# A change to a kernel

A Trainium2 kernel in Tile. Each change is traced through the code before it is run; then its result is given, and at the end why.

## The inputs

From the reference program:

~~~python
D_MODEL = 1024
BATCH = 1
SEQ = 512
DEPTH = 2
N_HEADS = 16
HEAD_DIM = D_MODEL // N_HEADS
N_KV_HEADS = 4
GROUP = N_HEADS // N_KV_HEADS
ROT_DIM = HEAD_DIM // 4
ROPE_THETA = 500000.0
WINDOW = 128
BLOCK = 128
CONV_WIDTH = D_MODEL
CONV_K = 3
D_FF = -(-8 * D_MODEL // (3 * 256)) * 256
Q_W = N_HEADS * HEAD_DIM
KV_W = N_KV_HEADS * HEAD_DIM
IN_COLS = Q_W + 2 * KV_W + 3 * CONV_WIDTH + 2 * D_MODEL
RMS_EPS = 1e-6
NEG_INF = -1e30
kernel_name = "hybrid_gated_swa_shortconv_encoder"
_drawn_inputs = setup_inputs
def setup_inputs(seed: int = 0) -> dict:
    key = jax.random.key(seed)
    ks = jax.random.split(key, 16)
    f32 = jnp.float32
    def nrm(k, shape, fan_in):
        return jax.random.normal(k, shape, f32) * (fan_in ** -0.5)
    def gain(k):
        return 1.0 + 0.05 * jax.random.normal(k, (DEPTH, D_MODEL), f32)
    return {
        "x": jax.random.normal(ks[0], (BATCH, SEQ, D_MODEL), f32),
        "g_pre_mix": gain(ks[1]),
        "w_in": nrm(ks[2], (DEPTH, D_MODEL, IN_COLS), D_MODEL),
        "attn_sink": 0.5 * jax.random.normal(ks[3], (DEPTH, N_HEADS), f32),
        "conv_w": nrm(ks[4], (DEPTH, CONV_K, CONV_WIDTH), CONV_K),
        "w_attn_proj": nrm(ks[5], (DEPTH, Q_W, D_MODEL), Q_W),
        "w_conv_proj": nrm(ks[6], (DEPTH, CONV_WIDTH, D_MODEL), CONV_WIDTH),
        "w_out": nrm(ks[7], (DEPTH, D_MODEL, D_MODEL), D_MODEL),
        "g_post_mix": gain(ks[8]),
        "g_pre_ffn": gain(ks[9]),
        "w_gate": nrm(ks[10], (DEPTH, D_MODEL, D_FF), D_MODEL),
        "w_up": nrm(ks[11], (DEPTH, D_MODEL, D_FF), D_MODEL),
        "w_down": nrm(ks[12], (DEPTH, D_FF, D_MODEL), D_FF),
        "g_post_ffn": gain(ks[13]),
    }
def setup_inputs(seed=0):
    import zlib
    import numpy as np
    out = dict(_drawn_inputs(seed))
    spreads = {}
    factors = {'attn_sink': 8.0}
    for name, (base, spread) in spreads.items():
        noise = np.random.default_rng([zlib.crc32(name.encode()), seed]).standard_normal(out[name].shape)
        drawn = base * np.exp(spread * noise) if base else spread * noise
        out[name] = __import__('jax').numpy.asarray(drawn.astype(out[name].dtype))
    for name, factor in factors.items():
        out[name] = (out[name] * factor).astype(out[name].dtype)
    return out
~~~

## The kernel

This version passes the check below. Parts that the changes do not touch are left out, as marked.

~~~python
from contextlib import ExitStack
import numpy as np
import concourse.bass as bass
import concourse.tile as tile
from concourse import mybir
from concourse.masks import make_identity
from concourse._compat import with_exitstack
F32 = mybir.dt.float32
F32R = mybir.dt.float32r
BF16 = mybir.dt.bfloat16
AF = mybir.ActivationFunctionType
ALU = mybir.AluOpType
P = 128
D = 1024
T = 512
KT = D // P
NT = T // P
DEPTH = 2
HEADS = 16
HD = 64
KV = 4
GROUP = HEADS // KV
ROT = HD // 4
DFF = 2816
FT = DFF // P
EPS = 1e-6
AHEAD = 5
FAR = 8
LEAD = 12
NEG = -1e30
THETA = 500000.0
# ... lines 32 to 54 left out
SWAP = [(i + ROT // 2) % ROT if i < ROT else i for i in range(32)]
@with_exitstack
def encoder(ctx: ExitStack, tc: tile.TileContext, a, out):
    nc = tc.nc
    cp = ctx.enter_context(tc.tile_pool(name="cp", bufs=1))
    wp = ctx.enter_context(tc.tile_pool(name="wp", bufs=1))
    up = ctx.enter_context(tc.tile_pool(name="up", bufs=1))
    sp = ctx.enter_context(tc.tile_pool(name="sp", bufs=1))
    pp = ctx.enter_context(tc.tile_pool(name="pp", bufs=8, space=bass.MemoryType.PSUM))
    E = mybir.EngineType
    def in_order(*engines):
        return tc.manual_schedule(engines=set(engines))
    names = {}
    def nm(s):
        names[s] = names.get(s, -1) + 1
        return f"{s}_{names[s]}"
    def bank():
        return pp.tile([P, 512], F32, tag="bank", name=nm("bank"))
    def unit(shape, dtype=F32R):
        return up.tile(shape, dtype, tag="u4", bufs=22, name=nm("u4"))
    def t4(shape, dtype=F32):
        return sp.tile(shape, dtype, tag="t4", bufs=6, name=nm("t4"))
    def t2(shape, dtype=F32):
        return sp.tile(shape, dtype, tag="t2", bufs=6, name=nm("t2"))
    def small(n, s="sm"):
        return sp.tile([P, n], F32, tag=s, bufs=4, name=nm(s))
    ident = cp.tile([P, P], F32, name="ident")
    make_identity(nc, ident)
    half = cp.tile([P, 1], F32, name="half")
    nc.vector.memset(half, -0.5)
    tab = cp.tile([P, 2 * T + 3 * P], F32, name="tab")
    cos, sin, mask = tab[:, :T], tab[:, T : 2 * T], tab[:, 2 * T :]
    sink = cp.tile([P, DEPTH * HEADS], F32, name="sink")
    cw = cp.tile([P, DEPTH, 3, KT], F32, name="cw")
    cw_rows = sp.tile([DEPTH * 3 * KT, P], F32, tag="t2", bufs=6, name="cw_rows")
    def load_constants():
        nc.sync.dma_start(tab, a["tab"])
        nc.sync.dma_start(sink, a["attn_sink"].rearrange("l h -> (l h)").partition_broadcast(P))
        nc.sync.dma_start(cw_rows, a["conv_w"].rearrange("l j (c p) -> (l j c) p", p=P))
    def taps():
        pt = bank()
        rows = DEPTH * 3 * KT
        nc.tensor.transpose(pt[:, :rows], cw_rows, ident[:rows, :rows])
        nc.vector.tensor_copy(cw.rearrange("p l j c -> p (l j c)"), pt[:, :rows])
    xd = [tc.dram_tile([T, D], F32, name=f"xd{i}") for i in range(2 * DEPTH - 1)]
    def split_w(raw, h, lo, eng=nc.vector):
        nc.scalar.copy(h, raw)
        eng.tensor_tensor(out=lo, in0=raw, in1=h.bitcast(F32), op=ALU.subtract)
    def split_by_dma(h, lo, src):
        nc.scalar.copy(h, src)
        nc.scalar.activation(lo, src, AF.Copy, scale=-1.0)
        nc.gpsimd.dma_start(out=lo.bitcast(F32), in_=src, accum_op=ALU.add)
    def raw_tile():
        return wp.tile([P, 1024], F32, tag="raw", bufs=3, name=nm("raw"))
    def load_cols(w, c0, n, k0=0):
        raw = raw_tile()
        k = 1024 // n
        nc.sync.dma_start(
            raw.rearrange("p (k c) -> p k c", k=k),
            w[k0 * P : (k0 + k) * P, c0 : c0 + n].rearrange("(k p) c -> p k c", p=P),
        )
        return raw
    def hl_tile():
        return wp.tile([P, 2, 512], F32R, tag="hl", bufs=8, name=nm("hl"))
    def split_cols(raw, n):
        tiles = []
        for hf in range(2):
            hl = hl_tile()
            split_w(raw[:, hf * 512 : hf * 512 + 512], hl[:, 0], hl[:, 1])
            tiles.append(hl.rearrange("p a (k c) -> p a k c", c=n))
        per = 512 // n
        return lambda part, k: tiles[k // per][:, part, k % per]
    def w_cols(w, c0):
        return split_cols(load_cols(w, c0, P), P)
    def w_rows(w, k, resident):
        raw = raw_tile()
        nc.sync.dma_start(raw, w[k * P : (k + 1) * P, :])
        halves = []
        for hf in range(2):
            hl = unit([P, 2, 512]) if resident else hl_tile()
            split_w(raw[:, hf * 512 : hf * 512 + 512], hl[:, 0], hl[:, 1])
            halves.append(hl)
        return halves
    def mm3(acc, wh, wl, xh, xl, first, last, goes_on=False):
        nc.tensor.matmul(acc, wh, xl, start=first, stop=False, skip_group_check=goes_on)
        nc.tensor.matmul(acc, wl, xh, start=False, stop=False, skip_group_check=goes_on)
        nc.tensor.matmul(acc, wh, xh, start=False, stop=last, skip_group_check=goes_on)
    def gemm_steps(w, c0, xs):
        hl = w_cols(w, c0)
        acc = bank()
        for k in range(KT):
            mm3(acc, hl(0, k), hl(1, k), xs(k, 0), xs(k, 1), k == 0, k == KT - 1)
            yield
        return acc
    def run(steps):
        while True:
            try:
                next(steps)
            except StopIteration as e:
                return e.value
    def gemm(w, c0, xs):
        return run(gemm_steps(w, c0, xs))
    def gemm_half(accs, hls, xs, h):
        ts = slice(h * 256, h * 256 + 256)
        for acc, hl in zip(accs, hls):
            for k in range(KT):
                mm3(acc[:, ts], hl(0, k), hl(1, k), xs(k, 0)[:, ts], xs(k, 1)[:, ts], k == 0, k == KT - 1)
    def split_to(h, lo, src):
        nc.scalar.copy(h, src)
        nc.vector.tensor_tensor(out=lo, in0=src, in1=h.bitcast(F32), op=ALU.subtract)
    def g_tile(g):
        t = t4([P, D])
        nc.sync.dma_start(t, g.partition_broadcast(P))
        return t
    def rstd(ss):
        v = small(1, "v")
        nc.vector.tensor_scalar(v, ss, EPS, None, op0=ALU.add)
        return inv_sqrt(v)
    def inv_sqrt(v):
        r = small(1, "r")
        nc.gpsimd.tensor_tensor(out=r, in0=v, in1=half, op=ALU.pow)
        return r
    def square_sum(src, n):
        junk = t2([P, n], BF16)
        s = small(1, "ss")
        nc.scalar.activation(junk, src, AF.Square, scale=1.0 / 32.0, accum_out=s)
        return s
    def scale_rows(x, r, g):
        nc.vector.scalar_tensor_tensor(x, x, r, g, op0=ALU.mult, op1=ALU.mult)
    def pre_norm(x, g, xs):
        r = rstd(square_sum(x, D))
        nc.vector.scalar_tensor_tensor(xs, x, r, g, op0=ALU.mult, op1=ALU.mult)
    def turn(t, xs, hT):
        ts = slice(t * P, (t + 1) * P)
        for hf in range(2):
            pt = bank()
            for j in range(4):
                nc.tensor.transpose(
                    pt[:, j * P : (j + 1) * P], xs[:, (4 * hf + j) * P : (4 * hf + j + 1) * P], ident
                )
            ks = slice(4 * hf, 4 * hf + 4)
            split_to(hT[:, 0, ks, ts], hT[:, 1, ks, ts], pt.rearrange("p (k c) -> p k c", k=4))
    def post_norm(accs, x, g, f, store=None):
        cs = [slice(hf * 512, hf * 512 + 512) for hf in range(2)]
        with in_order(E.DVE):
# ... lines 200 to 207 left out
            for c in cs[::-1] if store else [slice(0, D)]:
                nc.vector.scalar_tensor_tensor(x[:, c], f[:, c], r, x[:, c], op0=ALU.mult, op1=ALU.add)
                if store:
                    store(c)
    def down(w, n, keep, act, after, turned, ahead=lambda: None):
        accs = [[bank() for _ in range(2)] for _ in range(NT)]
        def step(t, k, hf, hl, ak):
            ts = slice(t * P, (t + 1) * P)
            mm3(accs[t][hf], ak[0][:, ts], ak[1][:, ts], hl[:, 0], hl[:, 1], k == 0, k == n - 1)
        for k in range(n - keep):
            halves, ak = w_rows(w, k, False), act(k)
            for t in range(NT):
                for hf in range(2):
                    step(t, k, hf, halves[hf], ak)
        kept = [(act(k), w_rows(w, k, True)) for k in range(n - keep, n)]
        ahead()
        for t in range(NT):
            for hf in range(2):
                for i, (ak, halves) in enumerate(kept):
                    step(t, n - keep + i, hf, halves[hf], ak)
                if hf == 0 and t > 1:
                    turned(t - 2)
            after(t, accs[t])
    def h_tile():
        return up.tile([P, 2, KT, T], F32R, tag="h", bufs=1, name=nm("h"))
    def xs_of(hT):
        return lambda k, part: hT[:, part, k, :]
    TH = T // 2
    KH = KT // 2
    def row_of(op, k):
        n = KH // len(op)
        return op[k // n][:, :, k % n]
    def put_parts(op, src, split, cs=slice(0, TH)):
        n = KH // len(op)
        for i, x in enumerate(op):
            split(x[:, 0, :, cs], x[:, 1, :, cs], src[:, i * n : i * n + n])
    class Mixed:
        def __init__(self, hT):
            self.part = {
                (i, j): tuple(hT[:, part, i * KH : i * KH + KH, j * TH : j * TH + TH] for part in range(2))
                for i in range(2) for j in range(2)
            }
            whole = lambda i, j: [hT[:, :, i * KH : i * KH + KH, j * TH : j * TH + TH]]
            self.ops = {1: whole(0, 0), 2: whole(1, 0), 3: whole(1, 1), 7: whole(0, 1)}
        def op(self, p):
            return self.ops[p]
        def sums(self):
            def whole(i, j):
                h, lo = (x.bitcast(F32) for x in self.part[i, j])
                x = t4([P, KH, TH])
                nc.vector.tensor_tensor(out=x, in0=h, in1=lo, op=ALU.add)
                return x
            def put(p, x):
                if p not in self.ops:
                    self.ops[p] = [unit([P, 2, KH // 2, TH]) for _ in range(2)]
                put_parts(self.ops[p], x, split_to)
            x12 = whole(0, 1)
            x11 = whole(0, 0)
            nc.vector.tensor_tensor(out=x11, in0=x11, in1=x12, op=ALU.subtract)
            put(5, x11)
            x22 = whole(1, 1)
            nc.vector.tensor_tensor(out=x12, in0=x22, in1=x12, op=ALU.subtract)
            nc.vector.scalar_tensor_tensor(x22, x22, -1.0, x11, op0=ALU.mult, op1=ALU.subtract)
            put(6, x22)
            put(7, x12)
            x21 = whole(1, 0)
            nc.vector.scalar_tensor_tensor(x21, x22, -1.0, x21, op0=ALU.mult, op1=ALU.subtract)
            put(4, x21)
    class Rights:
        def __init__(self):
            self.h = up.tile([P, 4, 2, KH, TH], F32R, tag="h", bufs=1, name=nm("h"))
            self.ops = {p: [self.h[:, i]] for i, p in enumerate((1, 2, 3, 5))}
            self.x = {}
        def op(self, p):
            if p not in self.ops:
                self.ops[p] = [unit([P, 2, KH // 2, TH]) for _ in range(2)]
            return self.ops[p]
        def full(self, name):
            if name not in self.x:
                self.x[name] = unit([P, KH, TH], F32)
            return self.x[name]
        def turn(self, t, xs):
            cs = slice(t % 2 * P, t % 2 * P + P)
            pts = []
            for hf in range(2):
                pt = bank()
                for j in range(4):
                    nc.tensor.transpose(
                        pt[:, j * P : (j + 1) * P], xs[:, (4 * hf + j) * P : (4 * hf + j + 1) * P], ident
                    )
                pts.append(pt.rearrange("p (k c) -> p k c", k=KH))
            if t < 2:
                for p, name, pt in ((1, "11", pts[0]), (2, "21", pts[1])):
                    x = self.full(name)[:, :, cs]
                    nc.scalar.copy(x, pt)
                    self.put(p, x, cs)
                return
            x11, x22, x12 = (self.full(n)[:, :, cs] for n in ("11", "22", "12"))
            nc.vector.tensor_tensor(out=x11, in0=x11, in1=pts[0], op=ALU.subtract)
            self.put(5, x11, cs)
            nc.scalar.copy(x22, pts[1])
            nc.vector.tensor_tensor(out=x12, in0=x22, in1=pts[0], op=ALU.subtract)
        def put(self, p, src, cs):
            put_parts(self.op(p), src, split_by_dma if p in (7, 4) else split_to, cs)
        def sums(self, t):
            cs = slice(t % 2 * P, t % 2 * P + P)
            x11, x21, x22, x12 = (self.full(n)[:, :, cs] for n in ("11", "21", "22", "12"))
            self.put(3, x22, cs)
            nc.vector.scalar_tensor_tensor(x22, x22, -1.0, x11, op0=ALU.mult, op1=ALU.subtract)
            self.put(6, x22, cs)
            self.put(7, x12, cs)
            nc.vector.scalar_tensor_tensor(x21, x22, -1.0, x21, op0=ALU.mult, op1=ALU.subtract)
            self.put(4, x21, cs)
    class Pair:
        wide = False
        by_dma = ()
        def __init__(self, r, w0, c0, w1, c1):
            self.r, self.at = r, ((w0, c0), (w1, c1))
            self.raw, self.hl, self.done, self.halves = [None, None], {}, set(), 0
        def load(self, n, raw):
            self.raw[n] = raw
            w, c = self.at[n]
            nc.sync.dma_start(
                raw.rearrange("p (k c) -> p k c", k=KT), w[:, c : c + P].rearrange("(k p) c -> p k c", p=P)
            )
        def need(self, p):
            if self.raw[0] is None:
                self.load(0, raw_tile())
            if self.raw[1] is None and p not in (2, 1):
                self.load(1, unit([P, 1024], F32))
        def prep(self, p):
            if p in self.done:
                return
            if p == 3:
                self.prep(6)
            self.done.add(p)
            self.need(p)
            l11, l12 = self.raw[0][:, :512], self.raw[0][:, 512:]
            if p not in (2, 1):
                l21, l22 = self.raw[1][:, :512], self.raw[1][:, 512:]
            if p == 5:
                self.sums = [t2([P, 512]) for _ in range(2)]
            add = lambda out, x, y: nc.vector.tensor_tensor(out=out, in0=x, in1=y, op=ALU.add)
            if p == 2:
                src = l12
            elif p == 1:
                src = l11
            elif p == 4:
                src = l22
            elif p == 5:
                src = self.sums[0]
                add(src, l21, l22)
            elif p == 6:
                src = self.sums[1]
                add(src, self.sums[0], l11)
            elif p == 3:
                src = self.sums[0]
                add(src, self.sums[1], l12)
            else:
                src = self.sums[1]
                add(src, l11, l21)
            hl = hl_tile()
            if p in self.by_dma:
                split_by_dma(hl[:, 0], hl[:, 1], src)
            else:
                split_w(src, hl[:, 0], hl[:, 1])
            self.hl[p] = hl.rearrange("p a (k c) -> p a k c", c=P)
        def product(self, p):
            if p in (2, 5) and self.wide:
                acc = bank()
                if p == 2:
                    self.b = acc
                else:
                    self.c = acc
            elif p == 2:
                two = bank()
                self.a, self.b = two[:, :TH], two[:, TH:]
            elif p == 5:
                self.c = bank()[:, :TH]
            elif p == 1:
                if self.wide:
                    self.a = bank()
                self.v = t4([P, 4, TH])
                self.out0, self.out1 = (self.v[:, i : i + 2].rearrange("p a t -> p (a t)") for i in (2, 0))
            acc = self.b if p == 2 else self.c if p in (5, 3) else self.a
            hl, op, new = self.hl.pop(p), self.r.op(p), p in (2, 1, 5)
            for k in range(KH):
                x = row_of(op, k)
                if self.wide:
                    nc.tensor.matmul(
                        acc.rearrange("p (a t) -> p a t", a=2), hl[:, 0, k], x,
                        start=new and k == 0, stop=False, skip_group_check=True,
                    )
                    nc.tensor.matmul(
                        acc[:, :TH], hl[:, 1, k], x[:, 0], start=False, stop=k == KH - 1, skip_group_check=True
                    )
                else:
                    mm3(acc, hl[:, 0, k], hl[:, 1, k], x[:, 0], x[:, 1], new and k == 0, k == KH - 1, not new)
            if p == 2:
                return
            v0, v1, v2, v3 = (self.v[:, i] for i in range(4))
            if p == 1:
                self.total(v0, self.a)
                self.plus(v2, v0, self.b)
            elif p == 5:
                self.total(v1, self.c)
            elif p in (6, 3):
                if p == 6:
                    self.total(v0, self.a)
                self.halves += 1
                if self.halves == 2:
                    self.plus(v3, v0, self.c)
                    self.first()
            elif p == 7:
                if self.wide:
                    nc.vector.tensor_tensor(out=v1, in0=self.a[:, TH:], in1=v1, op=ALU.add)
                nc.vector.scalar_tensor_tensor(v1, self.a[:, :TH], -1.0, v1, op0=ALU.mult, op1=ALU.subtract)
            elif p == 4:
                if self.wide:
                    self.total(v0, self.a)
                    self.a = v0
                self.second()
        def total(self, v, acc):
            if self.wide:
                nc.scalar.copy(v, acc[:, TH:])
                nc.vector.tensor_tensor(out=v, in0=acc[:, :TH], in1=v, op=ALU.add)
            else:
                nc.scalar.copy(v, acc)
        def plus(self, out, x, acc):
            nc.vector.tensor_tensor(out=out, in0=acc[:, :TH], in1=x, op=ALU.add)
            if self.wide:
                nc.vector.tensor_tensor(out=out, in0=acc[:, TH:], in1=out, op=ALU.add)
        def first(self):
            pass
        def second(self):
            pass
    EARLY = 5
    READY = 3
    def orders(n, early):
        after = {1: 2, 6: 1, 7: 6, 4: 7, 3: 5}
        seq, at, opened = [], {}, 0
        def free(i, p):
            before = after.get(p)
            if before is None:
                return True
            if (i, before) not in at:
                return False
            return p == 1 or len(seq) - at[i, before] >= 3
        for i in range(early):
            seq += [(i, 2), (i, 1)]
            at[i, 2], at[i, 1] = len(seq) - 2, len(seq) - 1
        for i, p in ((0, 5), (1, 5)) if early < 3 else ((0, 5), (1, 5), (2, 5), (0, 3), (1, 3)):
            at[i, p] = len(seq)
            seq.append((i, p))
        opened = early
        while len(seq) < 7 * n:
            left = [i for i in range(opened) if (i, 4) not in at]
            pick = next(
                ((i, p) for i in left for p in (5, 6, 3, 7, 4) if (i, p) not in at and free(i, p) and (p != 4 or (i, 3) in at)), None
            )
            if opened < n and (len(left) < 2 or pick is None):
                for p in (2, 1):
                    at[opened, p] = len(seq)
                    seq.append((opened, p))
                opened += 1
                continue
            if pick is None:
                pick = next((i, p) for i in left for p in (5, 6, 3, 7, 4) if (i, p) not in at)
            at[pick] = len(seq)
            seq.append(pick)
        return seq
    def run_pairs(pairs, seq, before=lambda n: None):
        for n, (i, p) in enumerate(seq):
            before(n)
            for j, q in seq[n : n + 2 * AHEAD]:
                pairs[j].need(q)
            for j, q in seq[n : n + FAR]:
                if q in pairs[j].by_dma:
                    pairs[j].prep(q)
            for j, q in seq[n : n + AHEAD]:
                pairs[j].prep(q)
            pairs[i].product(p)
    hT = h_tile()
    g = t4([P, D])
    normed = [t4([P, D]) for _ in range(NT)]
    xsrc = a["x"]
    seq, gate_seq = orders(FT, EARLY), orders(KT, 2)
    for l in range(DEPTH):
        w_in = a["w_in"][l]
        xs = xs_of(hT)
        def rope(acc):
            r1, r2 = t2([P, T]), t2([P, T])
            nc.vector.stream_shuffle(r2, acc, SWAP)
            nc.vector.tensor_tensor(out=r1, in0=acc, in1=cos, op=ALU.mult)
            nc.vector.tensor_tensor(out=r2, in0=r2, in1=sin, op=ALU.mult)
            nc.vector.tensor_tensor(out=r1, in0=r1, in1=r2, op=ALU.add)
            return r1
        lo_p, hi_p = slice(0, HD), slice(HD, P)
        kk = []
        def key_tile(acc):
            kr = rope(acc)
            for own, other in ((lo_p, hi_p), (hi_p, lo_p)):
                u = unit([P, 2, T])
                nc.scalar.copy(u[own, 0], kr[own])
                nc.scalar.copy(u[other, 0], kr[own])
                for to in (own, other):
                    nc.vector.tensor_tensor(out=u[to, 1], in0=kr[own], in1=u[own, 0].bitcast(F32), op=ALU.subtract)
                kk.append(u)
        vv = [unit([P, 2, KV, 2, HD]) for _ in range(2)]
        va = [None] * NT
        def value_product(t, ks=range(KT)):
            if ks[0] == 0:
                va[t] = bank()[:, : KV * HD]
            ts = slice(t * P, (t + 1) * P)
            for k in ks:
                h = hv[k // 4]
                mm3(va[t], xs(k, 0)[:, ts], xs(k, 1)[:, ts], h(0, k % 4), h(1, k % 4), k == 0, k == KT - 1)
        def value_split(t):
            dst = vv[t // 2][:, t % 2]
            split_to(dst[:, :, 0], dst[:, :, 1], va[t].rearrange("p (g d) -> p g d", g=KV))
        def value_tile(t):
            value_product(t)
            value_split(t)
        if l == 0:
            with in_order(E.PE, E.Activation, E.DVE, E.Pool, E.SP):
                idle = bank()
                def warm(n):
                    for _ in range(n):
                        nc.tensor.transpose(idle[:, :P], ident, ident)
                warm(30)
                raws = []
                for t in range(NT):
                    nc.sync.dma_start(normed[t], a["x"][t * P : (t + 1) * P, :])
                    if t == 0:
                        nc.sync.dma_start(g, a["g_pre_mix"][0].partition_broadcast(P))
# ... lines 543 to 589 left out
        for acc in ka:
            key_tile(acc)
        qs = [None] * KT
        def query_tile(n):
            acc = yield from gemm_steps(w_in, Q0 + n * P, xs)
            qr = rope(acc)
            u = unit([P, 2, T])
            for i, (own, other) in enumerate(((lo_p, hi_p), (hi_p, lo_p))):
                nc.scalar.copy(u[own, i], qr[own])
                nc.vector.tensor_tensor(out=u[other, i], in0=qr[own], in1=u[own, i].bitcast(F32), op=ALU.subtract)
            qs[n] = u
        def blocks(b):
            return max(b - 1, 0), min(b + 1, NT - 1)
# ... lines 603 to 645 left out
        def weights(at, n):
            pt = bank()
            for i, p in enumerate(at["p"]):
                nc.tensor.transpose(pt[:, i * P : (i + 1) * P], p[:, n * P : (n + 1) * P], ident)
            hl = t4([P, 2, T], F32R)
            split_to(hl[:, 0], hl[:, 1], pt)
            at["hl"] = hl
        def values(at, n):
# ... lines 654 to 658 left out
            v = vv[kb // 2][:, kb % 2, g].rearrange("p a d -> p (a d)")
            for part in range(2):
                nc.tensor.matmul(
                    o, v, hl[:, 1 - part], start=n == 0 and part == 0, stop=kb == hi_b and part == 1
                )
            if kb < hi_b:
                return
            ov = o.rearrange("p (n i c) -> p n i c", n=2, i=2)
            tmp = t2([P, 2, P])
            r = t2([P, 2, P])
            with in_order(E.Activation, E.DVE):
                nc.scalar.copy(tmp[lo_p], ov[hi_p, :, 0])
                nc.scalar.copy(tmp[hi_p], ov[lo_p, :, 1])
                nc.vector.tensor_tensor(out=r[hi_p], in0=ov[hi_p, :, 1], in1=tmp[hi_p], op=ALU.add)
                nc.vector.tensor_tensor(out=r[lo_p], in0=ov[lo_p, :, 0], in1=tmp[lo_p], op=ALU.add)
            for n in range(2):
                u = qs[2 * g + n]
                split_to(u[:, 0, b * P : (b + 1) * P], u[:, 1, b * P : (b + 1) * P], r[:, n])
        cy = [None] * KT
        held = {}
        def conv_job(c, which):
            if which == 0:
                acc = yield from gemm_steps(w_in, CX0 + c * P, xs)
                cx = t2([P, T])
                nc.scalar.copy(cx, acc)
                held["cx"] = cx
            elif which == 1:
                acc = yield from gemm_steps(w_in, CC0 + c * P, xs)
                u = t2([P, T + 2])
                nc.gpsimd.memset(u[:, 0:1], 0.0)
                nc.gpsimd.memset(u[:, T + 1 : T + 2], 0.0)
                nc.vector.tensor_tensor(out=u[:, 1 : T + 1], in0=acc, in1=held["cx"], op=ALU.mult)
                y = t2([P, T])
                nc.scalar.activation(y, u[:, :T], AF.Copy, scale=cw[:, l, 0, c : c + 1])
                for j in (1, 2):
                    nc.vector.scalar_tensor_tensor(
                        y, u[:, j : j + T], cw[:, l, j, c : c + 1], y, op0=ALU.mult, op1=ALU.add
                    )
                held["y"] = y
            else:
                acc = yield from gemm_steps(w_in, CB0 + c * P, xs)
                y = held["y"]
                nc.vector.tensor_tensor(out=y, in0=acc, in1=y, op=ALU.mult)
                u = unit([P, 2, T])
                split_to(u[:, 0], u[:, 1], y)
                cy[c] = u
        yc = [None] * KT
        def conv_proj(m):
            acc = yield from gemm_steps(a["w_conv_proj"][l], m * P, lambda k, part: cy[k][:, part])
            if m % 2 == 0:
                held["yc"] = unit([P, 2, T], F32)
            yc[m] = held["yc"][:, m % 2]
            nc.scalar.copy(yc[m], acc)
        def products():
            for c in range(KT):
                if 2 + c < KT:
                    yield from query_tile(2 + c)
                for i in range(3):
                    yield from conv_job(c, i)
            for m in range(KT):
                yield from conv_proj(m)
        units = [{"unit": (g, b)} for g in range(KV) for b in range(NT)]
        pieces = [[lambda: scores(units[0], 0)], [lambda: (scores(units[0], 2), softmax(units[0]))], [], [], []]
        behind = None
        for i, at in enumerate(units):
            lo_b, hi_b = blocks(at["unit"][1])
            ahead = units[i + 1] if i + 1 < len(units) else None
            for n in range(hi_b - lo_b + 1):
                first, second = [], []
                if behind:
                    second.append(lambda f=behind: values(*f))
                if ahead and n == 0:
                    first.append(lambda ahead=ahead: scores(ahead, 0))
                second.append(lambda at=at, n=n: weights(at, n))
                if ahead and n == 0:
                    second.append(lambda ahead=ahead: (scores(ahead, 2), softmax(ahead)))
                pieces += [first, second]
                behind = (at, n)
        pieces += [[], [lambda: values(*behind)]]
        for n in range(2):
            run(query_tile(n))
        steps = products()
        total, done = (KT - 2 + 4 * KT) * KT, 0
        for _ in range(LEAD):
            next(steps)
        total -= LEAD
        for i, piece in enumerate(pieces):
            for f in piece:
                f()
            while done * len(pieces) < total * (i + 1):
                next(steps, None)
                done += 1
        run(steps)
        mix, ya = [None] * KT, [None] * KT
        mixed = Mixed(hT)
        class Gates(Pair):
            by_dma = (4,)
            def first(self):
                nc.scalar.activation(self.out0, self.out0, AF.Sigmoid)
                nc.vector.tensor_tensor(out=self.out0, in0=self.out0, in1=ya[self.m], op=ALU.mult)
            def second(self):
                m, out = self.m, self.out1
                nc.scalar.activation(out[:, :TH], self.a, AF.Sigmoid, scale=-1.0)
                nc.scalar.activation(out[:, TH:], out[:, TH:], AF.Sigmoid)
                nc.vector.tensor_tensor(out=out, in0=out, in1=yc[m], op=ALU.mult)
                nc.vector.tensor_tensor(out=out, in0=out, in1=self.out0, op=ALU.add)
                u = unit([P, 2, T])
                split_to(u[:, 0], u[:, 1], out)
                mix[m] = u
        gates = []
        for m in range(KT):
            gates.append(Gates(mixed, w_in, GA0 + m * P, w_in, GB0 + m * P))
            gates[m].m = m
        mixed.sums()
        for m in range(KT):
            acc = gemm(a["w_attn_proj"][l], m * P, lambda k, part: qs[k][:, part])
            if m % 2 == 0:
                held["ya"] = t4([P, 2, T]) if m < KT // 2 else unit([P, 2, T], F32)
            ya[m] = held["ya"][:, m % 2]
            nc.scalar.copy(ya[m], acc)
        run_pairs(gates, gate_seq)
        r = Rights()
        gpo, gpr = g_tile(a["g_post_mix"][l]), g_tile(a["g_pre_ffn"][l])
        src, dst = xsrc, xd[2 * l]
        normed2 = [None] * NT
        def after_mix(t, accs):
            x, f = t4([P, D]), t4([P, D])
            nc.sync.dma_start(x, src[t * P : (t + 1) * P, :])
            post_norm(accs, x, gpo, f)
            nc.sync.dma_start(dst[t * P : (t + 1) * P, :], x)
            pre_norm(x, gpr, f)
            normed2[t] = f
            if t == 1:
                for p in (2, 1):
                    pairs[READY].prep(p)
        act = [None] * FT
        class Gated(Pair):
            def first(self):
                nc.scalar.activation(self.out0, self.out0, AF.Silu)
            def second(self):
                f = self.f
                if f % 2 == 0:
                    held["act"] = unit([P, 2, T], F32)
                out = act[f] = held["act"][:, f % 2]
                nc.vector.scalar_tensor_tensor(
                    out[:, :TH], self.a, -1.0, self.out0[:, :TH], op0=ALU.mult, op1=ALU.mult
                )
                nc.gpsimd.tensor_tensor(out=out[:, TH:], in0=self.v[:, 1], in1=self.out0[:, TH:], op=ALU.mult)
        pairs = []
        for f in range(FT):
            pairs.append(Gated(r, a["w_gate"][l], f * P, a["w_up"][l], f * P))
            pairs[f].f = f
            if READY <= f < EARLY:
                pairs[f].by_dma = (2, 1)
            if f >= EARLY:
                pairs[f].by_dma, pairs[f].wide = (4, 2), True
        def ahead():
            for i in range(READY):
                pairs[i].load(0, raw_tile())
            pairs[0].load(1, unit([P, 1024], F32))
            for i in range(READY, EARLY):
                pairs[i].load(0, unit([P, 1024], F32))
            pairs[1].load(1, unit([P, 1024], F32))
            for i, p in seq[: 2 * READY]:
                pairs[i].prep(p)
        with in_order(E.Pool):
            down(
                a["w_out"][l], KT, 5, lambda k: (mix[k][:, 0], mix[k][:, 1]), after_mix,
                lambda t: r.turn(t, normed2[t]), ahead,
            )
            for p in (2, 1):
                pairs[READY + 1].prep(p)
        xsrc = dst
        def turn_rest(n):
            if n == 1:
                r.turn(2, normed2[2])
                pairs[0].prep(5)
            if n == 2 * EARLY - 2:
                r.turn(3, normed2[3])
                pairs[1].prep(5)
                r.sums(2)
                r.sums(3)
        run_pairs(pairs, seq, turn_rest)
        last = l == DEPTH - 1
        gpo = g_tile(a["g_post_ffn"][l])
        if not last:
            hT = h_tile()
            gpr = g_tile(a["g_pre_mix"][l + 1])
        src, dst = xsrc, out if last else xd[2 * l + 1]
        normed = [None] * NT
        def after_ffn(t, accs):
            x, f = t4([P, D]), t4([P, D])
            nc.sync.dma_start(x, src[t * P : (t + 1) * P, :])
            if last:
                ts = slice(t * P, (t + 1) * P)
                post_norm(accs, x, gpo, f, lambda c: (nc.scalar if c.start else nc.sync).dma_start(dst[ts, c], x[:, c]))
                return
            post_norm(accs, x, gpo, f)
            nc.sync.dma_start(dst[t * P : (t + 1) * P, :], x)
            pre_norm(x, gpr, f)
            normed[t] = f
        def turned(t):
            if not last:
                turn(t, normed[t], hT)
        def parts_of(k):
            u = unit([P, 2, T])
            split_to(u[:, 0], u[:, 1], act[k])
            return u[:, 0], u[:, 1]
        down(a["w_down"][l], FT, 6, parts_of, after_ffn, turned)
        xsrc = dst
_INS = [
    "x", "g_pre_mix", "w_in", "attn_sink", "conv_w", "w_attn_proj", "w_conv_proj", "w_out",
    "g_post_mix", "g_pre_ffn", "w_gate", "w_up", "w_down", "g_post_ffn",
]
def kernel(**inputs):
    import concourse.bacc as bacc
    from concourse.bass_utils import run_bass_kernel_spmd as run
    nc = bacc.Bacc("TRN2", target_bir_lowering=False, num_devices=1)
    arrays, aps = {}, {}
    for name in _INS:
# ... lines 879 to 882 left out
        aps[name] = nc.dram_tensor(f"in_{name}_dram", v.shape, mybir.dt.from_np(v.dtype), kind="ExternalInput").ap()
    tab = shape_constants()
    arrays["tab_dram"] = tab
    aps["tab"] = nc.dram_tensor("tab_dram", tab.shape, F32, kind="ExternalInput").ap()
    out = nc.dram_tensor("out_0_dram", (T, D), F32, kind="ExternalOutput").ap()
# ... lines 888 to 892 left out
~~~

## The check

Each version is built for the chip and then run in the instruction-level simulator with its race detector on. The run must end, and the outputs must be finite and agree with the reference within bounds. A version can fail by a data race, a semaphore race, a deadlock, NaN or inf, wrong values, a read of memory that it has not written, or a refusal by the build. The simulator fills memory that was never written with NaN and refuses most reads of bytes that still belong to an earlier tile. Tile gives a tile its slot at its first write; tiles of one tag take their slots in the order in which the code first writes them, while other ready work may be reordered; a deadlock over slots is found when the kernel is built.

## Change 1, to the kernel above

~~~diff
--- before.py
+++ after.py
@@ -96,6 +96,7 @@
         rows = DEPTH * 3 * KT
         nc.tensor.transpose(pt[:, :rows], cw_rows, ident[:rows, :rows])
         nc.vector.tensor_copy(cw.rearrange("p l j c -> p (l j c)"), pt[:, :rows])
+    ycd = [tc.dram_tile([P, KT, T], F32, name=f"ycd{i}") for i in range(DEPTH)]
     xd = [tc.dram_tile([T, D], F32, name=f"xd{i}") for i in range(2 * DEPTH - 1)]
     def split_w(raw, h, lo, eng=nc.vector):
         nc.scalar.copy(h, raw)
@@ -340,6 +341,8 @@
                 return
             if p == 3:
                 self.prep(6)
+            if p == 7:
+                self.prep(3)
             self.done.add(p)
             self.need(p)
             l11, l12 = self.raw[0][:, :512], self.raw[0][:, 512:]
@@ -443,7 +446,8 @@
             pass
     EARLY = 5
     READY = 3
-    def orders(n, early):
+    SOON = 0
+    def orders(n, early, lag):
         after = {1: 2, 6: 1, 7: 6, 4: 7, 3: 5}
         seq, at, opened = [], {}, 0
         def free(i, p):
@@ -452,7 +456,7 @@
                 return True
             if (i, before) not in at:
                 return False
-            return p == 1 or len(seq) - at[i, before] >= 3
+            return p == 1 or len(seq) - at[i, before] >= lag
         for i in range(early):
             seq += [(i, 2), (i, 1)]
             at[i, 2], at[i, 1] = len(seq) - 2, len(seq) - 1
@@ -465,7 +469,7 @@
             pick = next(
                 ((i, p) for i in left for p in (5, 6, 3, 7, 4) if (i, p) not in at and free(i, p) and (p != 4 or (i, 3) in at)), None
             )
-            if opened < n and (len(left) < 2 or pick is None):
+            if opened < n and (len(left) < (2 if opened == n - 1 else 2) or pick is None):
                 for p in (2, 1):
                     at[opened, p] = len(seq)
                     seq.append((opened, p))
@@ -491,7 +495,11 @@
     g = t4([P, D])
     normed = [t4([P, D]) for _ in range(NT)]
     xsrc = a["x"]
-    seq, gate_seq = orders(FT, EARLY), orders(KT, 2)
+    seq = orders(FT, EARLY, 3)
+    merge_seq = []
+    for n, item in enumerate(orders(KT, 2, 3)):
+        tiles = range(5) if n == 0 else [5 + (n - 6) // 12] if n >= 6 and (n - 6) % 12 == 0 else []
+        merge_seq += [(KT + m, 0) for m in tiles if m < KT] + [item]
     for l in range(DEPTH):
         w_in = a["w_in"][l]
         xs = xs_of(hT)
@@ -702,13 +710,11 @@
                 u = unit([P, 2, T])
                 split_to(u[:, 0], u[:, 1], y)
                 cy[c] = u
-        yc = [None] * KT
         def conv_proj(m):
             acc = yield from gemm_steps(a["w_conv_proj"][l], m * P, lambda k, part: cy[k][:, part])
-            if m % 2 == 0:
-                held["yc"] = unit([P, 2, T], F32)
-            yc[m] = held["yc"][:, m % 2]
-            nc.scalar.copy(yc[m], acc)
+            y = t2([P, T])
+            nc.scalar.copy(y, acc)
+            nc.sync.dma_start(ycd[l][:, m], y)
         def products():
             for c in range(KT):
                 if 2 + c < KT:
@@ -749,10 +755,41 @@
                 next(steps, None)
                 done += 1
         run(steps)
-        mix, ya = [None] * KT, [None] * KT
+        mix, ya, yc = [None] * KT, [None] * KT, [None] * KT
         mixed = Mixed(hT)
+        class Projected:
+            by_dma = ()
+            def __init__(self, m):
+                self.m, self.raw, self.hl = m, None, None
+            def need(self, p):
+                if self.raw is None:
+                    self.raw = load_cols(a["w_attn_proj"][l], self.m * P, P)
+            def prep(self, p):
+                self.need(p)
+                if self.hl is None:
+                    self.hl = split_cols(self.raw, P)
+            def product(self, p):
+                m = self.m
+                if m % 2 == 0:
+                    held["ya"] = unit([P, 2, T], F32)
+                ya[m] = held["ya"][:, m % 2]
+                acc = bank()
+                for k in range(KT):
+                    mm3(acc, self.hl(0, k), self.hl(1, k), qs[k][:, 0], qs[k][:, 1], k == 0, k == KT - 1)
+                nc.scalar.copy(ya[m], acc)
+        def parts_of(x):
+            u = unit([P, 2, T])
+            split_to(u[:, 0], u[:, 1], x)
+            return u[:, 0], u[:, 1]
         class Gates(Pair):
-            by_dma = (4,)
+            by_dma, wide = (4,2,1), True
+            def product(self, p):
+                super().product(p)
+                m = self.m
+                if p == 2 and m % 2 == 0:
+                    u = unit([P, 2, T], F32)
+                    nc.sync.dma_start(u, ycd[l][:, m : m + 2])
+                    yc[m], yc[m + 1] = u[:, 0], u[:, 1]
             def first(self):
                 nc.scalar.activation(self.out0, self.out0, AF.Sigmoid)
                 nc.vector.tensor_tensor(out=self.out0, in0=self.out0, in1=ya[self.m], op=ALU.mult)
@@ -761,22 +798,20 @@
                 nc.scalar.activation(out[:, :TH], self.a, AF.Sigmoid, scale=-1.0)
                 nc.scalar.activation(out[:, TH:], out[:, TH:], AF.Sigmoid)
                 nc.vector.tensor_tensor(out=out, in0=out, in1=yc[m], op=ALU.mult)
-                nc.vector.tensor_tensor(out=out, in0=out, in1=self.out0, op=ALU.add)
-                u = unit([P, 2, T])
-                split_to(u[:, 0], u[:, 1], out)
-                mix[m] = u
+                if m < SOON:
+                    nc.vector.tensor_tensor(out=out, in0=out, in1=self.out0, op=ALU.add)
+                    mix[m] = parts_of(out)
+                    return
+                if (m - SOON) % 2 == 0:
+                    held["mix"] = unit([P, 2, T], F32)
+                mix[m] = held["mix"][:, (m - SOON) % 2]
+                nc.vector.tensor_tensor(out=mix[m], in0=out, in1=self.out0, op=ALU.add)
         gates = []
         for m in range(KT):
             gates.append(Gates(mixed, w_in, GA0 + m * P, w_in, GB0 + m * P))
             gates[m].m = m
         mixed.sums()
-        for m in range(KT):
-            acc = gemm(a["w_attn_proj"][l], m * P, lambda k, part: qs[k][:, part])
-            if m % 2 == 0:
-                held["ya"] = t4([P, 2, T]) if m < KT // 2 else unit([P, 2, T], F32)
-            ya[m] = held["ya"][:, m % 2]
-            nc.scalar.copy(ya[m], acc)
-        run_pairs(gates, gate_seq)
+        run_pairs(gates + [Projected(m) for m in range(KT)], merge_seq)
         r = Rights()
         gpo, gpr = g_tile(a["g_post_mix"][l]), g_tile(a["g_pre_ffn"][l])
         src, dst = xsrc, xd[2 * l]
@@ -823,7 +858,7 @@
                 pairs[i].prep(p)
         with in_order(E.Pool):
             down(
-                a["w_out"][l], KT, 5, lambda k: (mix[k][:, 0], mix[k][:, 1]), after_mix,
+                a["w_out"][l], KT, 5, lambda k: mix[k] if k < SOON else parts_of(mix[k]), after_mix,
                 lambda t: r.turn(t, normed2[t]), ahead,
             )
             for p in (2, 1):
@@ -860,11 +895,7 @@
         def turned(t):
             if not last:
                 turn(t, normed[t], hT)
-        def parts_of(k):
-            u = unit([P, 2, T])
-            split_to(u[:, 0], u[:, 1], act[k])
-            return u[:, 0], u[:, 1]
-        down(a["w_down"][l], FT, 6, parts_of, after_ffn, turned)
+        down(a["w_down"][l], FT, 6, lambda k: parts_of(act[k]), after_ffn, turned)
         xsrc = dst
 _INS = [
     "x", "g_pre_mix", "w_in", "attn_sink", "conv_w", "w_attn_proj", "w_conv_proj", "w_out",
~~~

### Trace

1. The diff, hunk by hunk.
 - `ycd`: one DRAM tile [128, 8, 512] per layer.
 - `Pair.prep`: `if p == 7: self.prep(3)`, which touches tags hl and t2.
 - `orders` takes `lag` (3, the old constant); `SOON = 0`; the conditional `2 if ... else 2` alters nothing.
 - `merge_seq`: eight items (8+m, 0) interleaved with the 56 gate items.
 - `conv_proj` writes a t2 tile and sends it to `ycd` instead of holding a u4 unit.
 - `Projected`: raw, two hl tiles, one bank and a u4 unit for `ya`.
 - `Gates`: `by_dma = (4,2,1)`, `wide = True`, `yc` reloaded from `ycd`, `mix` kept as F32 pairs.
 - The separate `w_attn_proj` loop goes; `run_pairs` takes gates plus projections.
 - `down` for `w_out` and `w_down` calls the moved `parts_of`.

2. Who writes `yc` before it is read? `nc.sync.dma_start(ycd[l][:, m], y)` covers m = 0..7, and all of them are emitted by the end of `run(steps)`, before the gates. The load of `ycd[l][:, m : m + 2]` comes at p = 2 of even m, giving [128, 2, 512] into a unit of that shape. `second` reads `yc[m]` only at p = 4. The DRAM tile is one that Tile tracks, as it tracks `xd`, so the load waits for both stores. Bytes and names agree.

3. `orders(8, 2, 3)` by hand. Items 0 to 5 are (0,2),(0,1),(1,2),(1,1),(0,5),(1,5); items 6 to 12 are (0,6),(0,3),(1,6),(0,7),(1,3),(1,7),(0,4). Then come (2,2),(2,1),(1,4),(3,2),(3,1). The last are (7,3),(7,7),(7,4). Merged: indices 0 to 4 are projections 0 to 4, index 5 is (0,2), 6 is (0,1), 7 is (1,2), 8 is (1,1), 9 is (0,5), 10 is (1,5), and 11 is projection 5. Projection 6 is at 24 and projection 7 at 37. `ya[5]` is first read by pair 5 at item 41, and `ya[7]` at item 53. Every `ya` is written in time.

4. Wide gates: is the arithmetic whole? `acc` takes high weights times [high | low] inputs in 512 columns, one bank, and `acc[:, :TH]` adds low weights times high inputs. `total` and `plus` add the two halves. At p = 4, `self.a = v0`, and `second` applies the sigmoid in place on `out[:, :TH]`, which is that same v0. Each opened group has its own bank, through `acc = bank()` at p = 2 and p = 5 and `if self.wide: self.a = bank()` at p = 1, so no `start` clears a neighbour's bits; this agrees with the Trainium skill's PSUM page on first_mm clearing the whole bank. The values hold.

5. Does the u4 tag (22 slots) overflow in code order? At index 0: `qs` 8, operands of products 4, 5, 6 take 6. Near index 35 the live units are 8 + 6, raws of pairs 4 and 5, `ya` 4-5 and 6-7, `yc` 2-3 and 4-5, `mix` 0-1 and 2-3: 14 + 8 = 22. Index 37 then ends the use of `qs`. The tag is exactly full, with nothing allocated between. It does not block.

6. The prep order: does `prep(3)` before 7 lose data? Product 3 needs `self.sums[1]` from 6, and 7 overwrites `sums[1]`; the added line keeps that order. Operands are VectorE adds in SBUF, legal.

7. Raw tiles at n = 0 of `run_pairs(gates + [...], merge_seq)`. The first loop is `for j, q in seq[n : n + 2 * AHEAD]: pairs[j].need(q)`, over indices 0 to 9. `Projected.need` calls `load_cols`, which takes a raw tile: R0 to R4. Then (0,2) takes R5 by `self.load(0, raw_tile())`, and (1,2) takes R6. Index 9 loads a u4 unit. The tag is `tag="raw", bufs=3`, so R0, R1 and R2 fill it. R3 must wait for one of those to be released, and R5 is first written after R3 and R4. A projection's raw tile is released only after `split_cols(self.raw, P)` has read it. Can that split proceed?

8. The hl tiles at n = 0. The second loop is `for j, q in seq[n : n + FAR]` with FAR = 8, so it covers indices 0 to 7. Projections have `by_dma = ()` and are skipped. The gates now have `by_dma = (4,2,1)`, so indices 5, 6, 7, which are (0,2), (0,1), (1,2), are prepped here: hl tiles H0, H1, H2. Only the third loop, `seq[n : n + AHEAD]`, preps projections 0 to 4: H3 and H4 for projection 0, and so on to H12.

9. H0's first write is `nc.scalar.copy(h, src)` in `split_by_dma`, with `src = l12 = self.raw[0][:, 512:]`, a part of R5. So H0 cannot be written until R5 is loaded. H3's first write reads R0 and would free R0 (together with H4). Tiles of one tag are first written in code order, so H3 follows H0.

10. Closing the chain: H0 needs R5; R5 follows R3; R3 needs a slot from R0, R1 or R2; those are released only by splits into H3 to H8; all of these follow H0. Could other ready work break it? The products of projections need H3 onward. No other reader or holder of R0 to R2 exists, and earlier raw tiles, from `conv_proj`, only return slots that R0 to R2 then take. Could hl being short matter instead? Eight slots are open at H0, so the block is the missing data of R5, not space. The cycle stands in layer 0 for any ordering of the engines.

11. Would the thirteen hl tiles alone also block? With H0 to H2 written, H3 to H7 fit, and projections 0 and 1 could multiply and release. That part would drain by itself, so the cycle in step 10 is the only one here. In the version before, gate sequences began with pairs, whose raws were the first of the run, so no prep jumped over raw tiles waiting behind it.

12. The later `down`: `parts_of` takes a unit per kept row, 5 + 10 for weights, with `mix` units leaving as they are read; `ahead` then adds 4, to 19. Nothing new blocks there. `post_norm`, `scores`, `softmax` and part of `values` are left out and do not bear on step 10.

13. Weighing: values, PSUM groups, DRAM traffic and unit counts hold as printed. The slot cycle between tags raw and hl at the first trip of the merged run rests on the two first-write orders and on no timing. It should be found while the kernel is built, before any value is computed. The forecast is a deadlock.

Verdict before the run: it deadlocks (chance of passing: 6 in 100).

### Result

The version deadlocked.

~~~text
DeadlockException: Deadlock detected!
Tile raw_47_3290 (needed by I-3291, InstDMACopy from kernel.py::113) is waiting for a slot of tag 'raw' of pool 'wp' (bufs=3); all of that tag's slots are held by raw_44_3284, raw_45_3286, raw_46_3288.
If the tiles on a line above must be live at the same time, raise bufs= for their tag or give some of them another tag.
  line 919, in kernel: with tile.TileContext(nc) as tc:
~~~

## Trying a fix

Step 10 found this cycle: `raw_47` is R3, and its holders `raw_44`, `raw_45` and `raw_46` are R0, R1 and R2. Projections must be split before the gates behind them; listing item 0 in `Projected.by_dma` lets the `FAR` loop do it in sequence order.

~~~diff
--- before.py
+++ after.py
@@ -759,5 +759,5 @@
         mixed = Mixed(hT)
         class Projected:
-            by_dma = ()
+            by_dma = (0,)
             def __init__(self, m):
                 self.m, self.raw, self.hl = m, None, None
~~~

Projections 0 to 4 now take ten hl tiles before pair 0. The first eight fit and free the raw slots; the ninth and tenth wait for product 0, which needs no later raw or hl tile. Projections 5, 6 and 7 are split before gates 2, 4 and 5 need their raw slots. The hl tag then peaks near eight, and u4 reaches exactly 22 near index 35, the main remaining risk. A pass is likely. Chance of passing: 85 in 100.

The patched version passed the check.

The pass confirms that the first trip no longer closes a cycle, with `bufs=3`, `FAR` and the merged sequence kept; the patched version was not run on a chip. Gate 0's first split now queues behind ten `hl` tiles, the last two waiting for product 0. The patch cures the fault. The run printed no tile counts, so the peaks in the forecast stay hand counts. No other printed place needs the mend.

## Why change 1 failed

The deciding rule comes from the statement of the check: tiles of one tag are first written in code order, so a free `hl` slot does not let a later split pass an earlier one whose source is not loaded. Before the change, `run_pairs` was given pairs alone, and the separate `w_attn_proj` loop split each raw tile right after its load, so no gate's early prep could overtake the split of a projection's raw tile.

On a chip. The build stops while the instructions are being ordered, so no program exists and nothing reaches a chip.

The trace in hindsight. Steps 7 to 10 decided it, and they hold. They derived seven raw tiles at n = 0 against three slots, three gate preps ahead of the projections, and a source for the first `hl` tile that stands behind the fourth raw tile. The message confirms the raw half; the `hl` half comes from the code, and the pass of the patched version supports it, since only the order of the preps changed.

The recount of the sequence (projections 5, 6 and 7 at 11, 24 and 37; first reads at items 41 and 53) and of the 22 `u4` units agrees. The failing version computed no values. The patched version leaves the arithmetic of step 4 and the later `down` of step 12 as they were, and its pass bears both out for the check. The deciding steps did not rest on left-out lines.

To carry over. When items that take more tiles are put into a run with several look-ahead windows, list the first writes of each tag in code order at the first trip. Check that no early prep reads a tile queued behind ones that only later preps release.
